# A change to a kernel

A Trainium2 kernel in raw Bass. Each change is traced through the code before it is run; then its result is given, and at the end why.

## The inputs

From the reference program:

~~~python
D_MODEL = 1024
BATCH = 1
SEQ = 128
DEPTH = 1
DEC_BATCH = 1
DEC_SEQ = 512
PAST_LEN = 128
GRID_W = 64
MIX_W = D_MODEL
LRU_W = MIX_W // 2
LRU_BLOCKS = 8
LRU_BS = LRU_W // LRU_BLOCKS
LRU_CONV = 4
LRU_PAD_L = 2
LRU_PAD_R = 1
RGLRU_C = 8.0
GLA_W = MIX_W - LRU_W
GLA_HEADS = 4
GLA_DV = GLA_W // GLA_HEADS
GLA_DK = GLA_DV // 2
GLA_QK = GLA_HEADS * GLA_DK
GLA_RANK = 16
GLA_TAU = 16.0
GLA_CHUNK = 64
N_GROUPS = 4
EXP_PER_GROUP = 4
N_EXPERTS = N_GROUPS * EXP_PER_GROUP
TOP_K_IN_GROUP = 2
D_EXPERT = 256
EPS = 1e-6
IN_SIZES = (LRU_W, LRU_W, GLA_QK, GLA_QK, GLA_W, GLA_W, 2 * GLA_RANK)
IN_SPLITS = tuple(int(s) for s in np.cumsum(IN_SIZES)[:-1])
IN_COLS = int(sum(IN_SIZES))
kernel_name = "hybrid_lru_gla_hmoe_diffusion_step"
~~~

The reference program's inputs, by name, type and shape:

~~~text
x_prompt: float32 [1, 128, 1024]
x_sample: float32 [1, 512, 1024]
state_lru: float32 [1, 1, 2, 512]
state_gla: float32 [1, 1, 2, 4, 64, 128]
c: float32 [1, 1024]
c_ctx: float32 [1024]
ada_w: float32 [1, 1024, 6144]
ada_b: float32 [1, 6144]
norm1_g: float32 [1, 1024]
w_in: float32 [1, 1024, 2592]
conv_w: float32 [1, 4, 512]
conv_b: float32 [1, 512]
lru_wr: float32 [1, 2, 8, 64, 64]
lru_br: float32 [1, 2, 512]
lru_wi: float32 [1, 2, 8, 64, 64]
lru_bi: float32 [1, 2, 512]
lru_lam: float32 [1, 2, 512]
gla_wg: float32 [1, 2, 16, 256]
gla_bg: float32 [1, 2, 256]
gla_norm_g: float32 [1, 128]
w_out: float32 [1, 1024, 1024]
norm2_g: float32 [1, 1024]
router_gw: float32 [1, 1024, 4]
router_gb: float32 [1, 4]
router_ew: float32 [1, 1024, 16]
router_eb: float32 [1, 16]
exp_w13: float32 [1, 16, 1024, 512]
exp_w2: float32 [1, 16, 256, 1024]
final_g: float32 [1024]
~~~

## The kernel

This version passes the check below. Parts that the changes do not touch are left out, as marked.

~~~python
from contextlib import ExitStack
import concourse.bass as bass
from concourse import mybir
F32 = mybir.dt.float32
I32 = mybir.dt.int32
U32 = mybir.dt.uint32
ALU = mybir.AluOpType
ACT = mybir.ActivationFunctionType
AX = mybir.AxisListType
P = 128
EPS = 1e-6
GRID_W = 64
CHUNK = 64
RGLRU_C = 8.0
GLA_TAU = 16.0
def hybrid_step(nc, x_prompt, x_sample, state_lru, state_gla, c, c_ctx, ada_w, ada_b, norm1_g, w_in,
# ... lines 17 to 19 left out
    D = x_sample.shape[2]
    NS = x_sample.shape[1]
    NP = x_prompt.shape[1]
    N = NS + NP
    KD = D // P
    NT = N // P
    ST = NS // P
    LW = lru_br.shape[2]
    LC = LW // P
    LB = lru_wr.shape[3]
    HEADS, DK, DV = state_gla.shape[3:]
    QK = HEADS * DK
# ... lines 32 to 34 left out
    SC = NS // CHUNK
    NG = router_gw.shape[2]
    NE = router_ew.shape[2]
    EG = NE // NG
    DE = exp_w2.shape[2]
    DC = DE // P
    NOV = 2 * N // P - 1
    NU = NE + NOV
    PAD = GRID_W + 3
    PADS = NS // GRID_W * PAD
    XLP = PADS + NP + 3
# ... lines 46 to 52 left out
    with ctx:
        def sb(name, shape, dt=F32):
            return ctx.enter_context(nc.sbuf_tensor(name, shape, dt))
        def sem(name):
            return ctx.enter_context(nc.semaphore(name))
        W_WORDS = KD * 512
        wring = sb("wring", [P, 3, W_WORDS])
        xres = sb("xres", [P, NT, D])
        mixT = sb("mixT", [P, KD, N])
# ... lines 62 to 64 left out
        gd = sb("gd", [P, N])
        TMPW = 12 * N + LC * XLP + LC * N + XLP + 16 * P
        tmp = sb("tmp", [P, TMPW])
# ... lines 68 to 100 left out
        rows = [[tmp[:, 0:D], tmp[:, D:2 * D], tmp[:, 4 * N:4 * N + D], tmp[:, 4 * N + D:4 * N + 2 * D]],
                [tmp[:, 10 * N:10 * N + D], tmp[:, 10 * N + D:10 * N + 2 * D], qk[:, 0:D], qk[:, D:2 * D]]]
        o0 = 14 * N
        h2 = tmp[:, o0:o0 + 2 * D].rearrange("p (b d) -> p b d", b=2)
        h2T = tmp[:, o0 + 2 * D:o0 + 4 * D].rearrange("p (b k n) -> p b k n", b=2, k=KD)
        mtmp = tmp[:, o0 + 4 * D:o0 + 5 * D]
# ... lines 107 to 112 left out
        gx = mix_flat[:, DC * D:DC * D + 2 * D].rearrange("p (b d) -> p b d", b=2)
# ... lines 114 to 117 left out
        aT = gd[:, 0:2 * DE].rearrange("p (b k n) -> p b k n", b=2, k=DC)
# ... lines 119 to 130 left out
        A2 = sb("A2", [P, 8, KD])
# ... lines 132 to 135 left out
        eps = sb("eps", [P, 1])
        zero = sb("zero", [P, P])
        ident = sb("ident", [P, P])
        ones = sb("ones", [P, P])
        before = sb("before", [P, P])
# ... lines 141 to 146 left out
        lfin_t = sb("lfin_t", [8, P])
        dec = sb("dec", [P, 4, NC])
# ... lines 149 to 169 stand in the diff
        tokid = sb("tokid", [P, NT])
        thresholds = sb("thresholds", [P, NT - 1])
        cnt = sb("cnt", [P, 6, NE])
        eidf = sb("eidf", [P, NOV + 1])
        eidi = sb("eidi", [P, NOV + 1], I32)
        slot_tok = sb("slot_tok", [P, NU], I32)
        slot_gate = sb("slot_gate", [P, NU])
        yidx = sb("yidx", [P, 2 * NT], I32)
# ... lines 178 to 180 left out
        ms = ctx.enter_context(nc.psum_tensor("ms", [P, 2, 512], F32))
        order = []
# ... lines 183 to 193 left out
        order += adaln(4, 5) + [("gd", "A")] + turned(4, 5) + [("k0", "A")]
        order += [(f"g{g}", "A") for g in range(4)] + [("k1", "A"), ("q0", "A")]
        order += gates_order(2) + gates_order(3) + [("q1", "A")] + adaln(6, 7)
        order += [("v0", "A")] + turned(6, 7) + [("v1", "A")] + adaln(8, 9)
        order += [("v2", "A")] + turned(8, 9) + [("v3", "A")] + adaln(10, 11) + [("v4", "A")] + turned(10, 11)
        for g in range(4):
            order += [(f"kT{g}", "A"), (f"at{g}0", "D"), (f"at{g}1", "D"), (f"og{g}", "A"), (f"kvA{g}", "D"), (f"kvB{g}", "D")]
        for t in range(4):
# ... lines 202 to 210 stand in the diff
        def product(name):
            return ps[:, place[name] % RING, :]
        wi = w_in[0].rearrange("(k p) n -> p k n", p=P)
        aw = ada_w[0].rearrange("(k p) n -> p k n", p=P)
        wo = w_out[0].rearrange("(k p) n -> p k n", p=P)
# ... lines 216 to 225 left out
        def weights(name):
            return wring[:, slot_of[name], :].rearrange("p (k n) -> p k n", k=KD)
# ... lines 228 to 234 left out
        consts = sem("consts")
# ... lines 236 to 241 left out
        product_ready = sem("product_ready")
        took = {"A": sem("act_took"), "D": sem("dve_took")}
        sums = sem("sums")
        roots = sem("roots")
# ... lines 246 to 264 left out
        rd_ready = sem("rd_ready")
        sg_in = sem("sg_in")
        att_ready = sem("att_ready")
        oroot = sem("oroot")
        rowsT = sem("rowsT")
# ... lines 270 to 275 stand in the diff
        lfin_ready = sem("lfin_ready")
        lfinT = sem("lfinT")
        lfin_t_out = sem("lfin_t_out")
        outs = sem("outs")
        logits_ready = sem("logits_ready")
        gexp = sem("gexp")
        gready = sem("gready")
        eexp = sem("eexp")
# ... lines 284 to 291 stand in the diff
        gx_in = [sem(f"gx_in{i}") for i in range(2)]
        x_turned = sem("x_turned")
        x_taken = sem("x_taken")
        hid = sem("hid")
        silu = sem("silu")
        act_ready = sem("act_ready")
        a_turned = sem("a_turned")
        a_taken = sem("a_taken")
        y_done = sem("y_done")
# ... lines 301 to 307 stand in the diff
        pair_sum = sem("pair_sum")
        ready_out = sem("ready_out")
# ... lines 310 to 312 left out
        at, off = [], 0
# ... lines 314 to 329 left out
        def wait_taken(eng, name):
            who, n = count(name)
            eng.wait_ge(took[who], n)
        def small_part(n):
            src, rows_n = sm_parts[n]
            if len(src.shape) == 2:
                src = src.rearrange("a (b n) -> (a b) n", n=P if rows_n > 1 else src.shape[-1])
# ... lines 337 to 469 left out
        def _(pool):
            n_chain = [0]
            def link(ins):
                n_chain[0] += 1
                ins.then_inc(pool_chain, 1)
                pool.wait_ge(pool_chain, n_chain[0])
# ... lines 476 to 515 left out
            def gather(u):
                b = u % 2
                if u >= 2:
                    pool.wait_ge(x_turned, u - 1)
# ... lines 520 to 533 stand in the diff
                        pool.wait_ge(ov["tok"], i + 1)
                        pool.sem_inc(ov_turns, 1)
                        pool.indirect_dma_start(gx[:, 0, :], None, h2_d[:, :],
                                                bass.IndirectOffsetOnAxis(ap=ov_tok[:, 0:1].bitcast(U32), axis=0)) \
                            .then_inc(ov["gx"], 16)
                        pool.wait_ge(ov["out"], (i + 1) * 16)
# ... lines 540 to 549 left out
        def _(act):
            A = nc.scalar.activation
            n_chain = [0]
            def chain(ins):
                n_chain[0] += 1
                ins.then_inc(act_chain, 1)
            def settle():
                act.wait_ge(act_chain, n_chain[0])
            def ready(name):
                act.wait_ge(product_ready, place[name] + 1)
                return product(name)
# ... lines 561 to 695 left out
            def take_yl(ch):
# ... lines 697 to 699 left out
                A(gd[:, :], ready(f"yl{ch}")[:, 0:N], ACT.Gelu_apprx_tanh).then_inc(took["A"], 1)
            wait_taken(act, "kvB3")
            for t in range(NT):
                src = ready(f"o{t}")
                for h in range(HEADS):
                    col = (h % 2) * 512 + (h // 2) * DV
                    chain(A(osq[:, h * DV:(h + 1) * DV], src[:, col:col + DV], ACT.Square, accum_out=orms[:, 0, t, h:h + 1]))
                settle()
# ... lines 708 to 729 stand in the diff
                    act.wait_ge(act_ready, u - 1)
                A(sact[:, u % 2, :], ms[:, u % 2, 0:DE], ACT.Silu).then_inc(silu, 1)
# ... lines 732 to 746 left out
            act.sem_inc(moe_done, 1)
            with act.If(n_over > 0):
                with act.Fori(0, NOV) as i:
                    with act.If(n_over > i):
                        act.wait_ge(ov["hid"], i + 1)
                        A(sact[:, 0, :], ms[:, 0, 0:DE], ACT.Silu).then_inc(ov["silu"], 1)
                        act.wait_ge(ov["y"], i + 1)
                        A(ysb[:, 0, :], ps[:, 2, :], ACT.Copy).then_inc(ov["yt"], 1)
                        act.wait_ge(ov["out"], (i + 1) * 16)
                        act.sem_inc(ov_turns, 1)
                    act.nop()
# ... lines 758 to 764 stand in the diff
            mm = nc.tensor.matmul
            def start(name):
                n = place[name]
                if n >= RING:
                    wait_taken(pe, order[n - RING][0])
                return product(name)
# ... lines 771 to 774 left out
            pe.wait_ge(consts, 1)
# ... lines 776 to 866 left out
            for g in range(4):
# ... lines 868 to 890 left out
                for name, chunks in ((f"kvA{g}", range(SC)), (f"kvB{g}", range(SC, NC))):
                    dst = start(name)
                    for cn in chunks:
                        half = slice((cn % 2) * CHUNK, (cn % 2 + 1) * CHUNK)
                        col = (cn % 2) * 512 + (cn - chunks[0]) // 2 * DV
# ... lines 896 to 906 left out
            def attend(t):
                dst = start(f"o{t}")
                cols = slice(t * P, (t + 1) * P)
                for h in range(HEADS):
                    tt, hh = h // 2, h % 2
# ... lines 912 to 926 left out
            def turn_o(t):
                dst = start(f"oT{t}")
                wait_taken(pe, f"o{t}")
                for h in range(HEADS):
                    i = nc.tensor.transpose(dst[:, h * P:(h + 1) * P], otok[:, t % 2, h * DV:(h + 1) * DV], ident[:, :])
                i.then_inc(product_ready, 1)
            for t in range(4):
                attend(t)
                wait_tile(pe, "yl", t)
                project(f"yl{t}", weights("yl"), t * P)
                if t:
# ... lines 938 to 991 stand in the diff
                if u:
                    pe.wait_ge(x_taken, u)
                for k in range(KD):
                    i = nc.tensor.transpose(ps[:, 0, k * P:(k + 1) * P], gx[:, b, k * P:(k + 1) * P], ident[:, :])
# ... lines 996 to 1013 left out
            def output(u):
# ... lines 1015 to 1017 left out
                for half in range(2):
                    if u:
                        pe.wait_ge(y_taken, 2 * u - 1 + half)
                    for k in range(DC):
# ... lines 1022 to 1028 stand in the diff
            hidden(1)
            for u in range(NE):
# ... lines 1031 to 1034 left out
                if u + 2 < NE:
                    hidden(u + 2)
# ... lines 1037 to 1042 stand in the diff
                        for k in range(KD):
                            m = nc.tensor.transpose(ps[:, 0, k * P:(k + 1) * P], gx[:, 0, k * P:(k + 1) * P], ident[:, :])
                        m.then_inc(ov["xT"], 1)
                        pe.wait_ge(ov["w"], (i + 1) * 32)
                        pe.wait_ge(ov["xg"], i + 1)
                        for k in range(KD):
                            m = mm(ms[:, 0, :], xgT[:, 0, k, :], e13[0][:, k, :], start=(k == 0), stop=(k == KD - 1))
                        m.then_inc(ov["hid"], 1)
                        pe.wait_ge(ov["act"], i + 1)
# ... lines 1052 to 1063 left out
            for n, t in enumerate(PE_SUMS):
                pe.wait_ge(yg_in[t], 32)
                for half in range(2):
                    cols = slice(half * 512, (half + 1) * 512)
# ... lines 1068 to 1071 left out
        def _(dve):
            V = nc.vector
            tt_, ts_, stt = V.tensor_tensor, V.tensor_scalar, V.scalar_tensor_tensor
            n_chain = [0]
            def chain(ins):
                n_chain[0] += 1
                ins.then_inc(dve_chain, 1)
            def settle():
                dve.wait_ge(dve_chain, n_chain[0])
            def link(ins):
                chain(ins)
                settle()
            def ready(name):
                dve.wait_ge(product_ready, place[name] + 1)
                return product(name)
# ... lines 1087 to 1111 left out
                V.tensor_reduce(mod[:, 4 * j:4 * j + 4, :], src, AX.X, ALU.add).then_inc(took["D"], 1)
# ... lines 1113 to 1279 left out
            def normed_o(t):
# ... lines 1281 to 1285 left out
                src = ready(f"o{t}").rearrange("p (b n) -> p b n", b=2)[:, :, 0:2 * DV].rearrange("p b (t n) -> p t b n", t=2)
                tt_(otok[:, t % 2, :].rearrange("p (t b n) -> p t b n", t=2, b=2), src, r, ALU.mult).then_inc(took["D"], 1)
            def gated_o(t):
                m = mixT[:, LC:, t * P:(t + 1) * P]
                stt(m, ready(f"oT{t}")[:, 0:512].rearrange("p (h n) -> p h n", h=HEADS), smT[:, GN:GN + 1], m,
                    ALU.mult, ALU.mult).then_inc(took["D"], 1)
            def gate_lru(ch):
                wait_taken(dve, f"yl{ch}")
                tt_(mixT[:, ch, :], mixT[:, ch, :], gd[:, :], ALU.mult).then_inc(yl_gated, 1)
            for t in range(NT):
                normed_o(t)
                if t < 4:
# ... lines 1298 to 1361 stand in the diff
                link(V.tensor_reduce(dst.rearrange("p (i t) -> p i t", i=2), oh_scr[:, :, :, :], AX.X, ALU.add))
            def across(row):
                return row.rearrange("p (a b e) -> p a b e", a=1, b=1).to_broadcast([P, 2, NT, NE])
            def full_units(dst, src, op, n, scr):
                m = NT - 1
# ... lines 1367 to 1412 stand in the diff
                    dve.wait_ge(hid, u - 1)
                V.tensor_copy(xgT[:, u % 2, :, :].rearrange("p k n -> p (k n)"), ps[:, 0, :]).then_inc(x_taken, 1)
            def activate(u):
                b = u % 2
                dve.wait_ge(silu, u + 1)
                if u >= 2:
                    dve.wait_ge(a_turned, u - 1)
                stt(act_sb[:, b, :], sact[:, b, :], slot_gate[:, u:u + 1], ms[:, b, DE:2 * DE], ALU.mult, ALU.mult).then_inc(act_ready, 1)
            def take_a(u):
                b = u % 2
                dve.wait_ge(a_turned, u + 1)
                if u >= 2:
                    dve.wait_ge(y_done, 2 * (u - 1))
# ... lines 1426 to 1431 stand in the diff
                take_a(u)
                if u + 2 < NE:
                    take_x(u + 2)
                    activate(u + 2)
# ... lines 1436 to 1441 stand in the diff
                        V.tensor_copy(ov_tok[:, :], slot_tok[:, bass.ds(i + NE, 1)]).then_inc(ov["tok"], 1)
                        dve.wait_ge(ov["tok"], i + 1)
                        dve.wait_ge(ov["xT"], i + 1)
                        V.tensor_copy(xgT[:, 0, :, :].rearrange("p k n -> p (k n)"), ps[:, 0, :]).then_inc(ov["xg"], 1)
                        dve.wait_ge(ov["silu"], i + 1)
                        stt(act_sb[:, 0, :], sact[:, 0, :], ov_gate[:, :], ms[:, 0, DE:2 * DE], ALU.mult, ALU.mult).then_inc(ov["act"], 1)
                        dve.wait_ge(ov["aT"], i + 1)
                        V.tensor_copy(aT[:, 0, :, :].rearrange("p k n -> p (k n)"), ps[:, 1, 0:DE]).then_inc(ov["at"], 1)
                        dve.wait_ge(ov["out"], (i + 1) * 16)
# ... lines 1451 to 1453 left out
            def add_experts(t):
                seq = 0 if t < ST else 1
# ... lines 1456 to 1495 left out
~~~

## The check

Each version is built for the chip and then run in the instruction-level simulator with its race detector on. The run must end, and the outputs must be finite and agree with the reference within bounds. A version can fail by a data race, a semaphore race, a deadlock, NaN or inf, wrong values, a read of memory that it has not written, or a refusal by the build. The simulator fills memory that was never written with NaN and refuses most reads of bytes that still belong to an earlier tile. The race detector takes semaphore waits and drains, with what follows from them, as order. Queue order serves between TensorE's matmuls and transposes, except in the row-tile case below; on another engine it does not order a compute instruction's write after an earlier compute instruction's read, whatever the distance. It also counts as data races, when nothing orders them, two engines on one PSUM bank and 32-partition quadrant, reads included; two matmuls from different row tiles of one tiling mode into one bank and quadrant; and two Pool instructions in which different Q7 cores both read or both write the same 16 partitions, the cores being counted from each operand's start partition. A wait on an engine's compute instruction covers its earlier compute instructions. Most reads of SBUF or PSUM bytes last written under another tensor's name are refused, padding included.

## Change 1, to the kernel above

~~~diff
--- before.py
+++ after.py
@@ -149,21 +149,28 @@
         st = sb("st", [P, 4, NT])
         rw = sb("rw", [P, KD, NG + NE])
         rbias = sb("rbias", [P, NG + NE])
-        free = [0]
-        def scratch_of(a, b):
-            w = tmp[:, free[0]:free[0] + a * b]
-            free[0] += a * b
-            assert free[0] <= 4 * N + D
-            return w.rearrange("p (a b) -> p a b", a=a)
+        spaces = {"mid": [4 * N + 2 * D, 10 * N], "end": [14 * N + 5 * D, TMPW]}
+        def scratch_of(a, b, space="end"):
+            lo, hi = spaces[space]
+            assert lo + a * b <= hi
+            spaces[space][0] += a * b
+            return tmp[:, lo:lo + a * b].rearrange("p (a b) -> p a b", a=a)
+        sel_a = scratch_of(2 * NT, P, "mid").rearrange("p (i t) n -> p i t n", i=2)
+        rwA = scratch_of(2 * KD, NG + NE, "mid").rearrange("p (s k) n -> p s k n", s=2)
+        cb = scratch_of(2, NG + NE, "mid")
+        shifted = scratch_of(2, NG + NE, "mid")
         lg = scratch_of(NT, NG + NE)
         r4 = scratch_of(8, NT * NG).rearrange("p a (t e) -> p a t e", t=NT)
-        r16 = scratch_of(4, NT * NE).rearrange("p a (t e) -> p a t e", t=NT)
-        sel_a = scratch_of(2 * NT, P)
-        sel_b = scratch_of(2 * NT, 2 * NU)
+        r16 = scratch_of(3, NT * NE).rearrange("p a (t e) -> p a t e", t=NT)
+        csum = scratch_of(NT, NE)
+        tok_sel = scratch_of(2, NT * NE).rearrange("p a (t e) -> p a t e", t=NT)
+        gate_sel = scratch_of(2, NT * NE).rearrange("p a (t e) -> p a t e", t=NT)
         oh_scr = scratch_of(2, NT * NE).rearrange("p a (t e) -> p a t e", t=NT)
         th_scr = scratch_of(NE, NT - 1)
         rt2 = scratch_of(6, 2 * NT)
         eid_c = scratch_of(NOV, NE)
+        ov_sel_a = tmp[:, 14 * N:14 * N + 2 * NT * P].rearrange("p (n q) -> p n q", n=2 * NT)
+        ov_sel_b = tmp[:, 14 * N + 2 * NT * P:14 * N + 2 * NT * (P + 2 * NOV)].rearrange("p (n q) -> p n q", n=2 * NT)
         rt = sb("rt", [P, 8, NT])
         w4 = sb("w4", [P, NG])
         numbers = sb("numbers", [P, P])
@@ -202,9 +209,7 @@
             order += [(f"o{t}", "D"), (f"yl{t}", "A")] + [(f"oT{t - 1}", "D")] * (t > 0)
         order += [("o4", "D"), ("oT3", "D")]
         for t in range(NT):
-            order += [(f"mx{t}", "D")] + [(f"oT{NT - 1}", "D")] * (t == 0)
-            if t:
-                order += [(f"hh{t - 1}", "A")]
+            order += [(f"hh{t - 1}", "A")] * (t > 0) + [(f"mx{t}", "D")] + [(f"oT{NT - 1}", "D")] * (t == 0)
         order += [(f"hh{NT - 1}", "A")]
         place = {name: n for n, (name, _) in enumerate(order)}
         RING = 3
@@ -270,6 +275,14 @@
         rows_t_out = sem("rows_t_out")
         rows_out = sem("rows_out")
         rows_in = [sem(f"rows_in{i}") for i in range(2)]
+        mx_half = sem("mx_half")
+        x1_half = sem("x1_half")
+        turned_half = sem("turned_half")
+        rows_half = sem("rows_half")
+        router_ready = sem("router_ready")
+        shift_terms = sem("shift_terms")
+        shift_sums = sem("shift_sums")
+        h2_scaled = sem("h2_scaled")
         h2_ready = sem("h2_ready")
         h2_out = [sem(f"h2_out{i}") for i in range(2)]
         zrow_out = sem("zrow_out")
@@ -284,8 +297,11 @@
         eready = sem("eready")
         choice = sem("choice")
         ranks = sem("ranks")
-        onehots = sem("onehots")
+        placed = sem("placed")
         tables = sem("tables")
+        gates_placed = sem("gates_placed")
+        gate_table = sem("gate_table")
+        totals_ready = sem("totals_ready")
         routed = sem("routed")
         e13_in = [sem(f"e13_in{i}") for i in range(4)]
         e2_in = [sem(f"e2_in{i}") for i in range(4)]
@@ -301,7 +317,7 @@
         y_taken = sem("y_taken")
         y_out = [sem(f"y_out{i}") for i in range(2)]
         moe_done = sem("moe_done")
-        ov = {n: sem("ov_" + n) for n in ("tok", "w", "gx", "xT", "xg", "hid", "silu", "act", "aT", "at", "y", "yt", "out", "sc")}
+        ov = {n: sem("ov_" + n) for n in ("tok", "w", "gx", "xT", "xg", "hid", "silu", "act", "aT", "at", "y", "yt", "out", "sel", "tab")}
         ov_turns = sem("ov_turns")
         yg_in = [sem(f"yg_in{t}") for t in range(NT)]
         fg_in = sem("fg_in")
@@ -520,14 +536,17 @@
                 pool.indirect_dma_start(gx[:, b, :], None, h2_d[:, :],
                                         bass.IndirectOffsetOnAxis(ap=slot_tok[:, u:u + 1].bitcast(U32), axis=0)) \
                     .then_inc(gx_in[b], 16)
+            for t in range(NT):
+                pool.wait_ge(h2_scaled, t + 1)
+                nc.gpsimd.tensor_tensor(h2[:, t % 2, :], h2[:, t % 2, :], rows[0 if t < ST else 1][2], ALU.add).then_inc(h2_ready, 1)
             pool.wait_ge(routed, 1)
             for i in range(2):
                 pool.wait_ge(h2_out[i], 16 * ((NT - i + 1) // 2))
             pool.wait_ge(zrow_out, 16 * (1 + NOV))
             for u in range(NE):
                 gather(u)
+            pool.wait_ge(moe_done, 1)
             n_over = pool.value_load(eidi[0:1, NOV:NOV + 1], min_val=0, max_val=NOV)
-            pool.wait_ge(moe_done, 1)
             with pool.If(n_over > 0):
                 with pool.Fori(0, NOV) as i:
                     with pool.If(n_over > i):
@@ -708,22 +727,38 @@
                 A(orms[:, 1, t, :], orms[:, 0, t, :], ACT.Sqrt, bias=eps[:, 0:1], scale=1 / DV).then_inc(oroot, 1)
                 if t < 4:
                     take_yl(t)
-            def take_rows(t):
-                if t >= 2:
+            def take_rows(t, half):
+                if t >= 2 and half == 0:
                     act.wait_ge(logits_ready, t - 1)
-                A(h2T[:, t % 2, :, :].rearrange("p k n -> p (k n)"), ready(f"hh{t}"), ACT.Copy).then_inc(took["A"], 1)
+                dst = h2T[:, t % 2, 4 * half:4 * half + 4, :].rearrange("p k n -> p (k n)")
+                if half == 0:
+                    act.wait_ge(turned_half, t + 1)
+                    A(dst, product(f"hh{t}")[:, 0:512], ACT.Copy).then_inc(rows_half, 1)
+                else:
+                    A(dst, ready(f"hh{t}")[:, 512:D], ACT.Copy).then_inc(took["A"], 1)
+            def square(t, half):
+                act.wait_ge(x1_half, 2 * t + half + 1)
+                cols = slice(512 * half, 512 * half + 512)
+                chain(A(gd[:, 0:512], xres[:, t, cols], ACT.Square, accum_out=st[:, 1 + 2 * half, t:t + 1]))
+                if half == 0:
+                    settle()
+                    chain(A(st[:, 0, t:t + 1], st[:, 1, t:t + 1], ACT.Identity, bias=eps[:, 0:1], scale=1 / D))
             for t in range(NT):
                 if t:
-                    take_rows(t - 1)
-                act.wait_ge(rd_ready, t + 1)
-                A(mtmp, xres[:, t, :], ACT.Square, accum_out=st[:, 3, t:t + 1]).then_inc(sums, 1)
-                act.wait_ge(sums, 2 + t)
-                A(rt[:, 1, t:t + 1], st[:, 3, t:t + 1], ACT.Sqrt, bias=eps[:, 0:1], scale=1 / D).then_inc(roots, 1)
-            take_rows(NT - 1)
+                    take_rows(t - 1, 0)
+                    take_rows(t - 1, 1)
+                square(t, 0)
+                if t == NT - 1:
+                    take_rows(t, 0)
+                square(t, 1)
+                if t == NT - 1:
+                    take_rows(t, 1)
+                settle()
+                A(rt[:, 1, t:t + 1], st[:, 3, t:t + 1], ACT.Sqrt, bias=st[:, 0, t:t + 1], scale=1 / D).then_inc(roots, 1)
             act.wait_ge(gready, 1)
             A(r4[:, 1, :, :], r4[:, 0, :, :], ACT.Exp).then_inc(gexp, 1)
             act.wait_ge(eready, 1)
-            A(r4[:, 4, :, :], r4[:, 3, :, :], ACT.Exp).then_inc(eexp, 1)
+            A(rt[:, 0, :], rt[:, 7, :], ACT.Exp).then_inc(eexp, 1)
             def silu_of(u):
                 act.wait_ge(hid, u + 1)
                 if u >= 2:
@@ -758,7 +793,7 @@
             for t in range(NT):
                 act.wait_ge(rd_ready, NT + t + 1)
                 A(yg[:, 2 * t + 1, :], xres[:, t, :], ACT.Square, accum_out=st[:, 0, t:t + 1]).then_inc(sums, 1)
-                act.wait_ge(sums, 2 + NT + t)
+                act.wait_ge(sums, 2 + t)
                 A(st[:, 2, t:t + 1], st[:, 0, t:t + 1], ACT.Sqrt, bias=eps[:, 0:1], scale=1 / D).then_inc(roots, 1)
         @block.tensor
         def _(pe):
@@ -938,54 +973,86 @@
                     turn_o(t - 1)
             attend(4)
             turn_o(3)
-            def turn_rows(t):
-                pe.wait_ge(h2_ready, t + 1)
+            def turn_rows(t, half):
+                pe.wait_ge(x1_half, 2 * t + half + 1)
                 dst = start(f"hh{t}")
-                for k in range(KD):
-                    i = nc.tensor.transpose(dst[:, k * P:(k + 1) * P], h2[:, t % 2, k * P:(k + 1) * P], ident[:, :])
-                i.then_inc(product_ready, 1)
-            def router(t):
-                wait_taken(pe, f"hh{t}")
-                for k in range(KD):
-                    i = mm(ms[:, 0, t * (NG + NE):(t + 1) * (NG + NE)], h2T[:, t % 2, k, :], rw[:, k, :],
-                           start=(k == 0), stop=(k == KD - 1))
-                i.then_inc(logits_ready, 1)
+                for k in range(4 * half, 4 * half + 4):
+                    i = nc.tensor.transpose(dst[:, k * P:(k + 1) * P], xres[:, t, k * P:(k + 1) * P], ident[:, :])
+                i.then_inc(product_ready if half else turned_half, 1)
+            def router(t, half):
+                if half:
+                    wait_taken(pe, f"hh{t}")
+                else:
+                    pe.wait_ge(rows_half, t + 1)
+                for k in range(4 * half, 4 * half + 4):
+                    i = mm(ms[:, 0, t * (NG + NE):(t + 1) * (NG + NE)], h2T[:, t % 2, k, :], rwA[:, 0 if t < ST else 1, k, :],
+                           start=(k == 0), stop=(k == KD - 1), skip_group_check=True)
+                if half:
+                    i.then_inc(logits_ready, 1)
+            def rank(t):
+                pe.wait_ge(choice, t + 1)
+                dst = ms[:, 1, 128 + t * NE:128 + (t + 1) * NE]
+                i = mm(dst, before[:, :], r16[:, 2, t, :], start=True, stop=(t == 0), skip_group_check=True)
+                if t:
+                    i = mm(dst, ones[:, :], csum[:, t - 1, :], start=False, stop=True, skip_group_check=True)
+                i.then_inc(ranks, 1)
+            def table(t):
+                pe.wait_ge(placed, t + 1)
+                for n in range(2):
+                    i = mm(ms[:, 0, 128:128 + NE], sel_a[:, n, t, :], tok_sel[:, n, t, :], start=(t == 0 and n == 0),
+                           stop=(t == NT - 1 and n == 1), skip_group_check=True)
+                if t == NT - 1:
+                    i.then_inc(tables, 1)
             wait_piece(pe, "wo0")
             wait_piece(pe, "wo1")
             pe.wait_ge(rows_t_out, 1)
             pe.wait_ge(lfin_t_out, 1)
             pe.wait_ge(yl_gated, LC)
+            def mix(t, half, ks):
+                w = weights(f"wo{half}")
+                for k in ks:
+                    i = mm(product(f"mx{t}")[:, half * 512:(half + 1) * 512], mixT[:, k, t * P:(t + 1) * P], w[:, k, :],
+                           start=(k == 0), stop=(k == KD - 1))
+                return i
             for t in range(NT):
                 wait_taken(pe, f"oT{t}")
-                dst = start(f"mx{t}")
-                for half in range(2):
-                    w = weights(f"wo{half}")
-                    for k in range(KD):
-                        i = mm(dst[:, half * 512:(half + 1) * 512], mixT[:, k, t * P:(t + 1) * P], w[:, k, :],
-                               start=(k == 0), stop=(k == KD - 1))
-                i.then_inc(product_ready, 1)
+                start(f"mx{t}")
+                mix(t, 0, range(0, 4))
+                if t:
+                    turn_rows(t - 1, 0)
+                    turn_rows(t - 1, 1)
+                if t >= 2:
+                    table(t - 2)
+                mix(t, 0, range(4, KD)).then_inc(mx_half, 1)
+                if t == 0:
+                    pe.wait_ge(shift_terms, 1)
+                    mm(ms[:, 1, 0:2 * (NG + NE)], ones[:, :], shifted[:, :, :].rearrange("p s n -> p (s n)"), start=True, stop=True) \
+                        .then_inc(shift_sums, 1)
+                if t:
+                    pe.wait_ge(router_ready, 1)
+                    router(t - 1, 0)
+                    router(t - 1, 1)
+                mix(t, 1, range(0, 6))
+                if t:
+                    rank(t - 1)
+                if t == NT - 1:
+                    turn_rows(t, 0)
+                mix(t, 1, range(6, KD)).then_inc(product_ready, 1)
                 if t == 0:
                     turn_o(NT - 1)
-                if t:
-                    turn_rows(t - 1)
-                if t >= 2:
-                    router(t - 2)
-            router(NT - 2)
-            turn_rows(NT - 1)
-            router(NT - 1)
-            pe.wait_ge(choice, 1)
-            pe.wait_ge(consts, 3)
-            chosen = r16[:, 2, :, :]
-            flat = chosen.rearrange("p t e -> p (t e)")
-            mm(ms[:, 1, 128:128 + NT * NE], before[:, :], flat, start=True, stop=False, skip_group_check=True)
-            for back in range(1, NT):
-                mm(ms[:, 1, 128 + back * NE:128 + NT * NE], ones[:, :], flat[:, 0:(NT - back) * NE], start=False,
-                   stop=(back == NT - 1), skip_group_check=True)
-            mm(ms[:, 1, 256:256 + NT * NE], ones[:, :], flat, start=True, stop=True, skip_group_check=True).then_inc(ranks, 1)
-            pe.wait_ge(onehots, 1)
+            router(NT - 1, 0)
+            table(NT - 2)
+            turn_rows(NT - 1, 1)
+            router(NT - 1, 1)
+            rank(NT - 1)
+            table(NT - 1)
+            mm(ms[:, 1, 256:256 + NE], ones[:, :], csum[:, NT - 1, :], start=True, stop=True, skip_group_check=True) \
+                .then_inc(totals_ready, 1)
+            pe.wait_ge(gates_placed, 1)
             for n in range(2 * NT):
-                i = mm(ms[:, 0, 128:128 + 2 * NU], sel_a[:, n, :], sel_b[:, n, :], start=(n == 0), stop=(n == 2 * NT - 1))
-            i.then_inc(tables, 1)
+                i = mm(ms[:, 0, 160:160 + NE], sel_a[:, n // NT, n % NT, :], gate_sel[:, n // NT, n % NT, :], start=(n == 0),
+                       stop=(n == 2 * NT - 1), skip_group_check=True)
+            i.then_inc(gate_table, 1)
             def turn_x(u):
                 b = u % 2
                 pe.wait_ge(gx_in[b], 16 * (u // 2 + 1))
@@ -1022,7 +1089,6 @@
                         i = mm(ps[:, 2, half * 512:(half + 1) * 512], aT[:, b, k, :], e2[u % 4][:, k, half * 512:(half + 1) * 512],
                                start=(k == 0), stop=(k == DC - 1))
                     i.then_inc(y_done, 1)
-            pe.wait_ge(routed, 1)
             turn_x(0)
             hidden(0)
             turn_x(1)
@@ -1037,6 +1103,10 @@
             pe.wait_ge(moe_done, 1)
             n_over = pe.value_load(eidi[0:1, NOV:NOV + 1], min_val=0, max_val=NOV)
             with pe.If(n_over > 0):
+                pe.wait_ge(ov["sel"], 1)
+                for n in range(2 * NT):
+                    m = mm(ms[:, 1, 0:2 * NOV], ov_sel_a[:, n, :], ov_sel_b[:, n, :], start=(n == 0), stop=(n == 2 * NT - 1))
+                m.then_inc(ov["tab"], 1)
                 with pe.Fori(0, NOV) as i:
                     with pe.If(n_over > i):
                         pe.wait_ge(ov["gx"], (i + 1) * 16)
@@ -1298,64 +1368,111 @@
                     gate_lru(t)
                 if t:
                     gated_o(t - 1)
-            for t in range(NT):
+            shift_scr = lg[:, :, :].rearrange("p t n -> p (t n)")
+            rwn = rw[:, :, :].rearrange("p k n -> p n k")
+            for s in range(2):
+                link(tt_(rwA[:, s, :, :].rearrange("p k n -> p n k"), rwn,
+                         A2[:, 4 * s + 2:4 * s + 3, :].to_broadcast([P, NG + NE, KD]), ALU.mult))
+                i = V.tensor_reduce(shifted[:, s, :], rwA[:, s, :, :].rearrange("p k n -> p n k"), AX.X, ALU.add)
+                if s == 0:
+                    chain(i)
+            i.then_inc(shift_terms, 1)
+            dve.wait_ge(shift_terms, 1)
+            for s in range(2):
+                i = tt_(rwA[:, s, :, :].rearrange("p k n -> p n k"), rwn,
+                        A2[:, 4 * s + 1:4 * s + 2, :].to_broadcast([P, NG + NE, KD]), ALU.mult)
+                if s == 0:
+                    chain(i)
+            i.then_inc(router_ready, 1)
+            def residual(t, half):
                 seq = 0 if t < ST else 1
-                dve.wait_ge(rows_in[seq], 16 * 4)
-                if t:
-                    dve.wait_ge(sums, 1 + t)
-                stt(mtmp, ready(f"mx{t}"), 1.0, rows[seq][0], ALU.mult, ALU.mult).then_inc(took["D"], 1)
-                wait_taken(dve, f"mx{t}")
-                if t == 0:
-                    gated_o(NT - 1)
-                tt_(xres[:, t, :], xres[:, t, :], mtmp, ALU.add).then_inc(rd_ready, 1)
+                cols = slice(512 * half, 512 * half + 512)
+                if half == 0:
+                    dve.wait_ge(rows_in[seq], 16 * 4)
+                    dve.wait_ge(mx_half, t + 1)
+                    link(tt_(mtmp[:, cols], product(f"mx{t}")[:, cols], rows[seq][0][:, cols], ALU.mult))
+                else:
+                    tt_(mtmp[:, cols], ready(f"mx{t}")[:, cols], rows[seq][0][:, cols], ALU.mult).then_inc(took["D"], 1)
+                    wait_taken(dve, f"mx{t}")
+                    if t == 0:
+                        gated_o(NT - 1)
+                tt_(xres[:, t, cols], xres[:, t, cols], mtmp[:, cols], ALU.add).then_inc(x1_half, 1)
+            def normed_rows(t):
+                seq = 0 if t < ST else 1
                 dve.wait_ge(roots, 2 + t)
                 link(V.reciprocal(rt[:, 2, t:t + 1], rt[:, 1, t:t + 1]))
                 if t >= 2:
                     dve.wait_ge(h2_out[t % 2], 16 * (t // 2))
-                    wait_taken(dve, f"hh{t - 2}")
-                link(stt(h2[:, t % 2, :], xres[:, t, :], rt[:, 2, t:t + 1], rows[seq][1], ALU.mult, ALU.mult))
-                tt_(h2[:, t % 2, :], h2[:, t % 2, :], rows[seq][2], ALU.add).then_inc(h2_ready, 1)
-            dve.wait_ge(logits_ready, NT)
-            lgv = ms[:, 0, 0:NT * (NG + NE)].rearrange("p (t e) -> p t e", t=NT)
-            b20 = rbias[:, :].rearrange("p (a e) -> p a e", a=1).to_broadcast([P, NT, NG + NE])
-            link(tt_(lg[:, :, :], lgv, b20, ALU.add))
+                dve.wait_ge(x1_half, 2 * t + 2)
+                stt(h2[:, t % 2, :], xres[:, t, :], rt[:, 2, t:t + 1], rows[seq][1], ALU.mult, ALU.mult).then_inc(h2_scaled, 1)
             def bc(ap, n):
                 return ap.rearrange("p (t a) -> p t a", a=1).to_broadcast([P, NT, n])
-            w4b = w4[:, :].rearrange("p (a e) -> p a e", a=1).to_broadcast([P, NT, NG])
             def first_max(dst, src, mx, scratch):
+                top = rt[:, 6, 0:1]
                 link(V.tensor_reduce(mx, src, AX.X, ALU.max))
-                link(tt_(scratch, src, bc(mx, NG), ALU.is_equal))
-                link(tt_(scratch, scratch, w4b, ALU.mult))
-                link(V.tensor_reduce(rt[:, 7, :], scratch, AX.X, ALU.max))
-                link(tt_(dst, scratch, bc(rt[:, 7, :], NG), ALU.is_equal))
-            first_max(r4[:, 2, :, :], lg[:, :, 0:NG], rt[:, 3, :], r4[:, 1, :, :])
+                link(stt(scratch, src, mx, w4[:, :], ALU.is_equal, ALU.mult))
+                link(V.tensor_reduce(top, scratch, AX.X, ALU.max))
+                link(ts_(dst, scratch, top, None, ALU.is_equal))
+            def by_group(ap):
+                return ap.rearrange("p (g e) -> p g e", g=NG)
+            def choose(t):
+                seq = 0 if t < ST else 1
+                dve.wait_ge(logits_ready, t + 1)
+                link(stt(lg[:, t, :], ms[:, 0, t * (NG + NE):(t + 1) * (NG + NE)], rt[:, 2, t:t + 1], cb[:, seq, :], ALU.mult, ALU.add))
+                first_max(r4[:, 2, t, :], lg[:, t, 0:NG], rt[:, 3, t:t + 1], r4[:, 7, t, :])
+                group = r4[:, 2, t, :].rearrange("p (g a) -> p g a", a=1).to_broadcast([P, NG, EG])
+                link(tt_(by_group(oh_scr[:, 0, t, :]), by_group(lg[:, t, NG:]), group, ALU.mult))
+                le = r4[:, 3, t, :]
+                link(V.tensor_reduce(le, oh_scr[:, 0, t, :].rearrange("p (g e) -> p e g", g=NG), AX.X, ALU.add))
+                first_max(r4[:, 5, t, :], le, rt[:, 4, t:t + 1], r4[:, 7, t, :])
+                link(stt(r4[:, 4, t, :], r4[:, 5, t, :], -3.0e38, le, ALU.mult, ALU.add))
+                first_max(r4[:, 6, t, :], r4[:, 4, t, :], rt[:, 5, t:t + 1], r4[:, 7, t, :])
+                pair = r4[:, 5:7, t, :].rearrange("p i (a e) -> p i a e", a=1).to_broadcast([P, 2, NG, EG])
+                link(tt_(r16[:, 0:2, t, :].rearrange("p i (g e) -> p i g e", g=NG), pair,
+                         r4[:, 2, t, :].rearrange("p (i g a) -> p i g a", i=1, a=1).to_broadcast([P, 2, NG, EG]), ALU.mult))
+                tt_(r16[:, 2, t, :], r16[:, 0, t, :], r16[:, 1, t, :], ALU.add).then_inc(choice, 1)
+                chain(ts_(tok_sel[:, :, t, :], r16[:, 0:2, t, :], tokid[:, t:t + 1], None, ALU.mult))
+                dve.wait_ge(choice, t + 1)
+                if t:
+                    chain(tt_(csum[:, t, :], csum[:, t - 1, :], r16[:, 2, t, :], ALU.add))
+                else:
+                    chain(V.tensor_copy(csum[:, 0, :], r16[:, 2, 0, :]))
+            rank, number, base, beyond, pos, unit = (rt2[:, n, :] for n in range(6))
+            def put(t):
+                dve.wait_ge(ranks, t + 1)
+                rk = ms[:, 1, 128 + t * NE:128 + (t + 1) * NE].rearrange("p (a e) -> p a e", a=1).to_broadcast([P, 2, NE])
+                link(tt_(oh_scr[:, :, t, :], r16[:, 0:2, t, :], rk, ALU.mult))
+                mine = rank.rearrange("p (i t) -> p t i", i=2)[:, t, :]
+                link(V.tensor_reduce(mine, oh_scr[:, :, t, :], AX.X, ALU.add))
+                tt_(sel_a[:, :, t, :], numbers[:, :].rearrange("p (a n) -> p a n", a=1).to_broadcast([P, 2, P]),
+                    mine.rearrange("p (i a) -> p i a", a=1).to_broadcast([P, 2, P]), ALU.is_equal).then_inc(placed, 1)
+            dve.wait_ge(consts, 3)
+            for t in range(NT):
+                residual(t, 0)
+                if t == 0:
+                    dve.wait_ge(shift_sums, 1)
+                    link(tt_(cb[:, :, :], ms[:, 1, 0:2 * (NG + NE)].rearrange("p (s n) -> p s n", s=2),
+                             rbias[:, :].rearrange("p (a e) -> p a e", a=1).to_broadcast([P, 2, NG + NE]), ALU.add))
+                if t:
+                    choose(t - 1)
+                    put(t - 1)
+                residual(t, 1)
+                normed_rows(t)
+            choose(NT - 1)
+            put(NT - 1)
             tt_(r4[:, 0, :, :], lg[:, :, 0:NG], bc(rt[:, 3, :], NG), ALU.subtract).then_inc(gready, 1)
-            le = lg[:, :, NG:]
-            def by_group(ap):
-                return ap.rearrange("p t (g e) -> p t g e", g=NG)
-            group = r4[:, 2, :, :].rearrange("p t (g a) -> p t g a", a=1).to_broadcast([P, NT, NG, EG])
-            def outer(dst, e4):
-                link(tt_(by_group(dst), e4.rearrange("p t (a e) -> p t a e", a=1).to_broadcast([P, NT, NG, EG]), group, ALU.mult))
-            link(tt_(by_group(r16[:, 0, :, :]), by_group(le), group, ALU.mult))
-            link(V.tensor_reduce(r4[:, 5, :, :], r16[:, 0, :, :].rearrange("p t (g e) -> p t e g", g=NG), AX.X, ALU.add))
-            link(V.tensor_reduce(rt[:, 4, :], r4[:, 5, :, :], AX.X, ALU.max))
-            tt_(r4[:, 3, :, :], r4[:, 5, :, :], bc(rt[:, 4, :], EG), ALU.subtract).then_inc(eready, 1)
+            tt_(rt[:, 7, :], rt[:, 5, :], rt[:, 4, :], ALU.subtract).then_inc(eready, 1)
+            dve.wait_ge(tables, 1)
+            ts_(slot_tok[:, 0:NE], ms[:, 0, 128:128 + NE], float(N), None, ALU.add).then_inc(routed, 1)
             dve.wait_ge(gexp, 1)
+            dve.wait_ge(eexp, 1)
             link(V.tensor_reduce(rt[:, 5, :], r4[:, 1, :, :], AX.X, ALU.add))
-            link(V.reciprocal(rt[:, 5, :], rt[:, 5, :]))
-            dve.wait_ge(eexp, 1)
-            ex = r4[:, 4, :, :]
-            first_max(r4[:, 5, :, :], ex, rt[:, 0, :], r4[:, 7, :, :])
-            link(stt(ex, r4[:, 5, :, :], -2.0, ex, ALU.mult, ALU.add))
-            first_max(r4[:, 6, :, :], ex, rt[:, 1, :], r4[:, 7, :, :])
-            link(tt_(rt[:, 2, :], rt[:, 0, :], rt[:, 1, :], ALU.add))
-            link(V.reciprocal(rt[:, 2, :], rt[:, 2, :]))
+            link(ts_(rt[:, 2, :], rt[:, 0, :], 1.0, None, ALU.add))
             link(tt_(rt[:, 2, :], rt[:, 2, :], rt[:, 5, :], ALU.mult))
-            for i2 in range(2):
-                chain(tt_(rt[:, i2, :], rt[:, i2, :], rt[:, 2, :], ALU.mult))
-            outer(r16[:, 0, :, :], r4[:, 5, :, :])
-            outer(r16[:, 1, :, :], r4[:, 6, :, :])
-            tt_(r16[:, 2, :, :], r16[:, 0, :, :], r16[:, 1, :, :], ALU.add).then_inc(choice, 1)
+            link(V.reciprocal(rt[:, 6, :], rt[:, 2, :]))
+            link(tt_(rt[:, 7, :], rt[:, 6, :], rt[:, 0, :], ALU.mult))
+            gates_of = rt[:, 6:8, :].rearrange("p i (t a) -> p i t a", a=1).to_broadcast([P, 2, NT, NE])
+            tt_(gate_sel[:, :, :, :], r16[:, 0:2, :, :], gates_of, ALU.mult).then_inc(gates_placed, 1)
             oh = r16[:, 0:2, :, :]
             def pick(dst, what):
                 link(tt_(oh_scr[:, :, :, :], oh, what, ALU.mult))
@@ -1367,46 +1484,30 @@
                 link(tt_(scr, src.rearrange("p (n a) -> p n a", a=1).to_broadcast([P, n, m]),
                          thresholds[:, :].rearrange("p (a m) -> p a m", a=1).to_broadcast([P, n, m]), op))
                 link(V.tensor_reduce(dst, scr, AX.X, ALU.add))
-            pick(rt2[:, 1, :], across(numbers[:, 0:NE]))
-            dve.wait_ge(ranks, 1)
-            totals = ms[:, 1, 256:256 + NT * NE].rearrange("p (t e) -> p e t", t=NT)
-            link(V.tensor_reduce(cnt[:, 0, :], totals, AX.X, ALU.add))
-            full_units(cnt[:, 1, :], cnt[:, 0, :], ALU.is_gt, NE, th_scr[:, 0:NE, :])
-            link(V.tensor_tensor_scan(cnt[:, 2, :], ones[:, 0:NE], cnt[:, 1, :], 0.0, ALU.mult, ALU.add))
-            link(stt(cnt[:, 3, :], cnt[:, 2, :], float(NE - 1), cnt[:, 1, :], ALU.add, ALU.subtract))
-            rk = ms[:, 1, 128:128 + NT * NE].rearrange("p (a t e) -> p a t e", a=1, t=NT).to_broadcast([P, 2, NT, NE])
-            rank, number, base, beyond, pos, unit = (rt2[:, n, :] for n in range(6))
-            pick(rank, rk)
-            pick(base, across(cnt[:, 3, :]))
-            full_units(beyond, rank, ALU.is_ge, 2 * NT, th_scr[:, 0:2 * NT, :])
-            link(stt(pos, beyond, -float(P), rank, ALU.mult, ALU.add))
-            link(tt_(base, base, beyond, ALU.add))
-            link(tt_(base, base, number, ALU.subtract))
-            link(stt(base, beyond, 1.0, base, ALU.min, ALU.mult))
-            link(tt_(unit, number, base, ALU.add))
-            def each(col, n):
-                return col.rearrange("p (c a) -> p c a", a=1).to_broadcast([P, 2 * NT, n])
-            def rows_of(row, n):
-                return row.rearrange("p (a n) -> p a n", a=1).to_broadcast([P, 2 * NT, n])
-            link(tt_(sel_a[:, :, :], rows_of(numbers[:, :], P), each(pos, P), ALU.is_equal))
-            link(tt_(sel_b[:, :, NU:2 * NU], rows_of(numbers[:, 0:NU], NU), each(unit, NU), ALU.is_equal))
-            tok = tokid[:, :].rearrange("p (a t b) -> p a t b", a=1, b=1).to_broadcast([P, 2, NT, NU])
-            link(tt_(sel_b[:, :, 0:NU].rearrange("p (i t) u -> p i t u", i=2), sel_b[:, :, NU:2 * NU].rearrange("p (i t) u -> p i t u", i=2), tok, ALU.mult))
-            gates_of = rt[:, 0:2, :].rearrange("p i t -> p (i t)")
-            tt_(sel_b[:, :, NU:2 * NU], sel_b[:, :, NU:2 * NU], each(gates_of, NU), ALU.mult).then_inc(onehots, 1)
-            link(stt(rank, unit, float(P), pos, ALU.mult, ALU.add))
-            chain(V.tensor_copy(yidx[:, :], rank))
-            link(tt_(eid_c[:, :, :], cnt[:, 2, :].rearrange("p (a e) -> p a e", a=1).to_broadcast([P, NOV, NE]),
-                     numbers[:, 0:NOV].rearrange("p (n a) -> p n a", a=1).to_broadcast([P, NOV, NE]), ALU.is_le))
-            link(V.tensor_reduce(eidf[:, 0:NOV], eid_c[:, :, :], AX.X, ALU.add))
-            link(ts_(eidf[:, 0:NOV], eidf[:, 0:NOV], float(NE - 1), None, ALU.min))
-            link(V.tensor_copy(eidf[:, NOV:NOV + 1], cnt[:, 2, NE - 1:NE]))
-            chain(V.tensor_copy(eidi[:, :], eidf[:, :]))
-            dve.wait_ge(tables, 1)
-            chain(ts_(slot_tok[:, :], ms[:, 0, 128:128 + NU], float(N), None, ALU.add))
-            settle()
-            V.tensor_copy(slot_gate[:, :], ms[:, 0, 128 + NU:128 + 2 * NU]).then_inc(routed, 1)
-            dve.wait_ge(routed, 1)
+            dve.wait_ge(totals_ready, 1)
+            link(V.tensor_copy(cnt[:, 0, :], ms[:, 1, 256:256 + NE]))
+            dve.wait_ge(gate_table, 1)
+            chain(V.tensor_copy(slot_gate[:, 0:NE], ms[:, 0, 160:160 + NE]))
+            def count_units():
+                pick(number, across(numbers[:, 0:NE]))
+                full_units(cnt[:, 1, :], cnt[:, 0, :], ALU.is_gt, NE, th_scr[:, 0:NE, :])
+                link(V.tensor_tensor_scan(cnt[:, 2, :], ones[:, 0:NE], cnt[:, 1, :], 0.0, ALU.mult, ALU.add))
+                link(stt(cnt[:, 3, :], cnt[:, 2, :], float(NE - 1), cnt[:, 1, :], ALU.add, ALU.subtract))
+                pick(base, across(cnt[:, 3, :]))
+                full_units(beyond, rank, ALU.is_ge, 2 * NT, th_scr[:, 0:2 * NT, :])
+                link(stt(pos, beyond, -float(P), rank, ALU.mult, ALU.add))
+                link(tt_(base, base, beyond, ALU.add))
+                link(tt_(base, base, number, ALU.subtract))
+                link(stt(base, beyond, 1.0, base, ALU.min, ALU.mult))
+                link(tt_(unit, number, base, ALU.add))
+                link(stt(number, unit, float(P), pos, ALU.mult, ALU.add))
+                chain(V.tensor_copy(yidx[:, :], number))
+                link(tt_(eid_c[:, :, :], cnt[:, 2, :].rearrange("p (a e) -> p a e", a=1).to_broadcast([P, NOV, NE]),
+                         numbers[:, 0:NOV].rearrange("p (n a) -> p n a", a=1).to_broadcast([P, NOV, NE]), ALU.is_le))
+                link(V.tensor_reduce(eidf[:, 0:NOV], eid_c[:, :, :], AX.X, ALU.add))
+                link(ts_(eidf[:, 0:NOV], eidf[:, 0:NOV], float(NE - 1), None, ALU.min))
+                link(V.tensor_copy(eidf[:, NOV:NOV + 1], cnt[:, 2, NE - 1:NE]))
+                link(V.tensor_copy(eidi[:, :], eidf[:, :]))
             def take_x(u):
                 dve.wait_ge(x_turned, u + 1)
                 if u >= 2:
@@ -1426,6 +1527,7 @@
                 V.tensor_copy(aT[:, b, :, :].rearrange("p k n -> p (k n)"), ps[:, 1, 0:DE]).then_inc(a_taken, 1)
             take_x(0)
             take_x(1)
+            count_units()
             activate(0)
             activate(1)
             for u in range(NE):
@@ -1436,6 +1538,20 @@
             dve.wait_ge(moe_done, 1)
             n_over = dve.value_load(eidi[0:1, NOV:NOV + 1], min_val=0, max_val=NOV)
             with dve.If(n_over > 0):
+                def each(col, n):
+                    return col.rearrange("p (c a) -> p c a", a=1).to_broadcast([P, 2 * NT, n])
+                def rows_of(row, n):
+                    return row.rearrange("p (a n) -> p a n", a=1).to_broadcast([P, 2 * NT, n])
+                chain(tt_(ov_sel_a[:, :, :], rows_of(numbers[:, :], P), each(pos, P), ALU.is_equal))
+                link(tt_(ov_sel_b[:, :, NOV:2 * NOV], rows_of(numbers[:, NE:NU], NOV), each(unit, NOV), ALU.is_equal))
+                tok = tokid[:, :].rearrange("p (a t b) -> p a t b", a=1, b=1).to_broadcast([P, 2, NT, NOV])
+                link(tt_(ov_sel_b[:, :, 0:NOV].rearrange("p (i t) u -> p i t u", i=2),
+                         ov_sel_b[:, :, NOV:2 * NOV].rearrange("p (i t) u -> p i t u", i=2), tok, ALU.mult))
+                tt_(ov_sel_b[:, :, NOV:2 * NOV], ov_sel_b[:, :, NOV:2 * NOV], each(rt[:, 6:8, :].rearrange("p i t -> p (i t)"), NOV),
+                    ALU.mult).then_inc(ov["sel"], 1)
+                dve.wait_ge(ov["tab"], 1)
+                chain(ts_(slot_tok[:, NE:NU], ms[:, 1, 0:NOV], float(N), None, ALU.add))
+                link(V.tensor_copy(slot_gate[:, NE:NU], ms[:, 1, NOV:2 * NOV]))
                 with dve.Fori(0, NOV) as i:
                     with dve.If(n_over > i):
                         V.tensor_copy(ov_gate[:, :], slot_gate[:, bass.ds(i + NE, 1)])
~~~

### Trace

1. Hunks in order.
- Scratch: regions "mid" [4N+2D, 10N) and "end" [14N+5D, TMPW); new `rwA`, `cb`, `shifted`, `csum`, `tok_sel`, `gate_sel`, overflow aliases.
- Ring order: `hh{t-1}` now precedes `mx{t}`.
- Semaphores: halves, `placed`, `tables`, `gate_table`, `totals_ready` and others.
- Pool: the `h2` add moves here; `value_load` follows `moe_done`.
- ACT: halved `take_rows` and `square`; `sums` count reduced.
- PE: `router`, `rank`, `table` interleaved with `mix` in `ms` banks 0 and 1; the `routed` wait goes.
- DVE: router weights, per-tile `choose` and `put`, late `count_units`, overflow tables on demand.

2. Sizes: N=640, D=1024, NT=5, NE=16, NG+NE=20, NOV=9, NU=25. "mid" is 4608..6400, 1792 words; 1280+320+40+40=1680 fits. XLP=536+128+3=667, so TMPW=7680+2668+2560+667+2048=15623. "end" starts at 14080 with 1543 words; 100+160+240+80+160+160+160+64+60+144=1328 fits. Both asserts hold. Earlier aliases of "mid" are partly left out, so nothing is concluded about them.

3. Ring. Let mx0 be place a. Then oT4=a+1, hh0=a+2, mx1=a+3, hh1=a+4, mx2=a+5, up to mx4=a+9, hh4=a+10. PE completes hh0 inside trip 1 before `mix(1,1,range(6,KD))`, so `product_ready` rises in the listed order. `start("mx2")` waits for hh0, taken by ACT at trip 1. `start("hh1")` waits for oT4, taken in `residual(0,1)`. `start("hh4")` waits for mx3, already taken. No count goes wrong.

4. Does a cycle arise? Trip 4 on PE: mx half 0 gives `mx_half`=5; DVE's `residual(4,0)` gives `x1_half`=9; `router(3)` gives `logits_ready`=4; `choose(3)` gives `choice`=4, which `rank(3)` needs; `turn_rows(4,0)` needs `x1_half`=9, already due. Then `product_ready` frees `residual(4,1)`, `x1_half`=10, and `square(4,1)`. ACT runs `take_rows(4,0)` between the squares, needing `turned_half`=5, which PE issued before. In a middle trip, t=2, `table(0)` needs `placed`>=1, from `put(0)` in DVE trip 1. No cycle appears.

5. Bank conflicts on `ms`. Bank 0 is read by `choose(t-1)` after `logits_ready`. PE's next bank-0 write is `table(t-1)` behind `placed`, or for the last tile `router(4,0)`, behind `rank(3)`'s wait `choice`>=4. `choice` follows the linked read. Bank 1: `put` reads after `ranks`, and the next `rank` waits on a later `choice`. `cb` reads the shift sums before `choice`=1, which `rank(0)` awaits. The totals matmul follows `table(4)`'s wait on `placed`=5. Halves of `mx` and `hh` are 512 fp32, separate banks. These close.

6. Accumulation in bank 0. Could one group's start disturb another? The router has `start=(k == 0)` per tile on columns 0..99. The table sum over all tiles has `start=(t == 0 and n == 0)` on columns 128..143 and stays open until t=4, n=1. The Trainium skill's PSUM page states that a starting matmul clears the written bits of the whole 2 KiB bank over the quadrants it writes, while data stays, and that a later matmul without start overwrites where the bit is clear. Both outputs span 128 partitions, so they share every quadrant.

7. PE's bank-0 sequence by hand, in program order (matmuls start and complete in order):
- trip 1: `router(0)`.
- trip 2: `table(0)`, n=0 starts, n=1 adds; T0 held. Then `router(1)` with k=0 start clears the bits of columns 128..143.
- trip 3: `table(1)`, n=0 without start: bit clear, overwrites T0; n=1 adds. Then `router(2)` clears.
- trip 4: `table(2)` overwrites T1; `router(3)` clears.
- after: `router(4,0)` clears; `table(3)` overwrites T2 and sets bits; `router(4,1)` has no start and adds properly; `table(4)` adds to T3.
The final columns hold T3+T4 only. `skip_group_check=True` alters no written bit on the chip.

8. Consumer: `ts_(slot_tok[:, 0:NE], ms[:, 0, 128:128 + NE], float(N), None, ALU.add)`. Any slot whose token lies in tiles 0..2 reads 0 and becomes 640, the row after the last token. So 384 of 640 tokens are not gathered to their experts' slots. Whatever that row holds (the name `zrow_out` suggests zeros), the expert result for those tokens is not theirs. The index stays at or below N, so no out-of-bounds access follows. The values stay finite.

9. The other groups. `rank(t)` opens and closes its two matmuls adjacent to each other in bank 1; no start falls between. The gate table's start at columns 160.. clears bits but keeps the token data; DVE has read it anyway, since `gates_placed` follows linked operations issued after the `slot_tok` read. The gate group is contiguous, so gates are complete.

10. The removed `pe.wait_ge(routed, 1)`: `turn_x(0)` waits on `gx_in`, whose gather follows `routed`, so `ps` is free. `take_x(0)` follows the `slot_gate` read on DVE, and its `x_taken` covers it; the wait in `hidden` is left out. `activate(0)` reads `slot_gate` after the links of `count_units`, which cover the chained copy.

11. ACT: `gd[:, 0:512]` is rewritten only after `settle()`; `st` rows 0, 1, 3 are settled before `Sqrt`. `sums` drops five increments and its wait becomes 2+t, consistent. Pool's `h2` add uses SBUF only, legal for it, and waits for `h2_scaled`. DVE rewrites `h2` after `h2_out`. The load wait for `rw` before DVE's `rwA` build is in left-out lines, so nothing rests on it.

12. Weighing: no printed race or cycle was found; the unseen wait for `rw` and unseen aliases of "mid" remain. The interleaved starts in bank 0 lose the token table of tiles 0 to 2 on every schedule, since all those matmuls are on one in-order queue. The PSUM page warns that such a loss raises no error and shows only in the numbers. The forecast is finite but wrong outputs.

Verdict before the run: it gives wrong values (chance of passing: 4 in 100).

### Result

The version deadlocked.

~~~text
DeadlockException: Deadlock detected!
simulate(): machine quiescent with 29 timeline(s) still parked — deadlock:
  core 0 I-1079: parked on SemWait { wait: SyncWait { sync_type: semaphore, id: 147, ant_name: Some("rd_ready"), wait_mode: sem_ge_imm, wait_value: Some(6), wait_reg: None }, receive_overhead_ns: 8 }
  core 0 I-306: parked on SemWait { wait: SyncWait { sync_type: semaphore, id: 230, ant_name: Some("ready_out"), wait_mode: sem_ge_imm, wait_value: Some(1), wait_reg: None }, receive_overhead_ns: 0 }
  core 0 I-3962: parked on SemWait { wait: SyncWait { sync_type: semaphore, id: 129, ant_name: Some("dve_chain"), wait_mode: sem_ge_imm, wait_value: Some(290), wait_reg: None }, receive_overhead_ns: 7 }
[cut]
~~~

## Trying a fix

The first line is ACT's `act.wait_ge(rd_ready, NT + t + 1)` at t=0, value 6. The old residual loop supplied five counts with `.then_inc(rd_ready, 1)`; the change moved that addition to `x1_half`, so they are missing. The third line, `dve_chain` at 290, very likely belongs to DVE's tail: five `chain`/`link` calls now stand inside `with dve.If(n_over > 0)`. Building raises `n_chain` by five always, but a skipped branch adds nothing, so the next `settle` cannot pass. `ready_out` likely follows from these; the message is cut. A repair can supply five `rd_ready` counts, and counts for the branch that stay inside it. Counting each reciprocal keeps every later threshold, left-out ones included; `ov["sel"]` serves the branch. Steps 6 to 8 already give the lost token table, mended by one start in bank 0.

~~~diff
--- before.py
+++ after.py
@@ -987,5 +987,5 @@
                 for k in range(4 * half, 4 * half + 4):
                     i = mm(ms[:, 0, t * (NG + NE):(t + 1) * (NG + NE)], h2T[:, t % 2, k, :], rwA[:, 0 if t < ST else 1, k, :],
-                           start=(k == 0), stop=(k == KD - 1), skip_group_check=True)
+                           start=(t == 0 and k == 0), stop=(k == KD - 1), skip_group_check=True)
                 if half:
                     i.then_inc(logits_ready, 1)
@@ -1000,5 +1000,5 @@
                 pe.wait_ge(placed, t + 1)
                 for n in range(2):
-                    i = mm(ms[:, 0, 128:128 + NE], sel_a[:, n, t, :], tok_sel[:, n, t, :], start=(t == 0 and n == 0),
+                    i = mm(ms[:, 0, 128:128 + NE], sel_a[:, n, t, :], tok_sel[:, n, t, :], start=False,
                            stop=(t == NT - 1 and n == 1), skip_group_check=True)
                 if t == NT - 1:
@@ -1104,5 +1104,5 @@
             n_over = pe.value_load(eidi[0:1, NOV:NOV + 1], min_val=0, max_val=NOV)
             with pe.If(n_over > 0):
-                pe.wait_ge(ov["sel"], 1)
+                pe.wait_ge(ov["sel"], 4)
                 for n in range(2 * NT):
                     m = mm(ms[:, 1, 0:2 * NOV], ov_sel_a[:, n, :], ov_sel_b[:, n, :], start=(n == 0), stop=(n == 2 * NT - 1))
@@ -1401,5 +1401,6 @@
                 seq = 0 if t < ST else 1
                 dve.wait_ge(roots, 2 + t)
-                link(V.reciprocal(rt[:, 2, t:t + 1], rt[:, 1, t:t + 1]))
+                V.reciprocal(rt[:, 2, t:t + 1], rt[:, 1, t:t + 1]).then_inc(rd_ready, 1)
+                dve.wait_ge(rd_ready, t + 1)
                 if t >= 2:
                     dve.wait_ge(h2_out[t % 2], 16 * (t // 2))
@@ -1543,14 +1544,17 @@
                 def rows_of(row, n):
                     return row.rearrange("p (a n) -> p a n", a=1).to_broadcast([P, 2 * NT, n])
-                chain(tt_(ov_sel_a[:, :, :], rows_of(numbers[:, :], P), each(pos, P), ALU.is_equal))
-                link(tt_(ov_sel_b[:, :, NOV:2 * NOV], rows_of(numbers[:, NE:NU], NOV), each(unit, NOV), ALU.is_equal))
+                tt_(ov_sel_a[:, :, :], rows_of(numbers[:, :], P), each(pos, P), ALU.is_equal).then_inc(ov["sel"], 1)
+                tt_(ov_sel_b[:, :, NOV:2 * NOV], rows_of(numbers[:, NE:NU], NOV), each(unit, NOV), ALU.is_equal).then_inc(ov["sel"], 1)
+                dve.wait_ge(ov["sel"], 2)
                 tok = tokid[:, :].rearrange("p (a t b) -> p a t b", a=1, b=1).to_broadcast([P, 2, NT, NOV])
-                link(tt_(ov_sel_b[:, :, 0:NOV].rearrange("p (i t) u -> p i t u", i=2),
-                         ov_sel_b[:, :, NOV:2 * NOV].rearrange("p (i t) u -> p i t u", i=2), tok, ALU.mult))
+                tt_(ov_sel_b[:, :, 0:NOV].rearrange("p (i t) u -> p i t u", i=2),
+                    ov_sel_b[:, :, NOV:2 * NOV].rearrange("p (i t) u -> p i t u", i=2), tok, ALU.mult).then_inc(ov["sel"], 1)
+                dve.wait_ge(ov["sel"], 3)
                 tt_(ov_sel_b[:, :, NOV:2 * NOV], ov_sel_b[:, :, NOV:2 * NOV], each(rt[:, 6:8, :].rearrange("p i t -> p (i t)"), NOV),
                     ALU.mult).then_inc(ov["sel"], 1)
                 dve.wait_ge(ov["tab"], 1)
-                chain(ts_(slot_tok[:, NE:NU], ms[:, 1, 0:NOV], float(N), None, ALU.add))
-                link(V.tensor_copy(slot_gate[:, NE:NU], ms[:, 1, NOV:2 * NOV]))
+                ts_(slot_tok[:, NE:NU], ms[:, 1, 0:NOV], float(N), None, ALU.add).then_inc(ov["sel"], 1)
+                V.tensor_copy(slot_gate[:, NE:NU], ms[:, 1, NOV:2 * NOV]).then_inc(ov["sel"], 1)
+                dve.wait_ge(ov["sel"], 6)
                 with dve.Fori(0, NOV) as i:
                     with dve.If(n_over > i):
~~~

`rd_ready` regains its five counts, each after the finished residual row, and the skipped branch no longer leaves `dve_chain` five short. In bank 0 the single start clears every column once, so each router tile and the token table overwrite first and add afterwards. The new counts run to 4 for PE and 6 for DVE. Left-out waits, aliases of "mid" or a race that the deadlock hid could still fail the run; these keep the chance moderate. Chance of passing: 72 in 100.

The patched version passed the check.

The run confirms that the three mended places together pass the check; the patched version was not run on a chip. It does not show which hunk was needed, nor whether the overflow branch ran, so the 4 and 6 on `ov["sel"]` are not proven alone. The patch cures the fault: missing counts are supplied, and no overlap or part of the change is given up. Lowering ACT's wait to `t + 1` is another place, if the left-out DVE lines hold no wait that needs the old counts.

## Why change 1 failed

The deciding rule comes from the code: a semaphore wait needs increments that are actually executed. The Trainium skill's page on debugging hangs names unsatisfiable waits as a cause, so a chip would hang too. On `rd_ready` it always would, if the left-out tail of DVE adds one count per tile, as ACT's wait implies. On `dve_chain` it would whenever the branch is skipped; that the wait for 290 stands after the branch is inferred, since its line is left out. Before the change each residual addition counted on `rd_ready`, and the slot tables were built outside any runtime branch.

The trace in hindsight. Step 11 recounted `sums` ("drops five increments and its wait becomes 2+t") but not `rd_ready`, although its surviving wait is a context line beside that very `sums` edit. Step 4 looked for cycles only in the tile loop, and step 12's "no printed race or cycle was found" took that as enough. No step visited the new `chain` and `link` calls under `dve.If`, although the printed definition increments `n_chain[0]` whether or not the branch runs. So the forecast of step 12, finite but wrong outputs, did not hold: the run never ended.

The fault of steps 6 to 8 is real by the PSUM page: each router start from tile 1 on clears the bits of the open token sum. It was not run to its numbers, since the hang came first. The patched version does not have it: bank 0 keeps only the start of the first router matmul until the token table has been read, so nothing clears the open sum.

To carry over. When a rewritten loop drops or renames a `then_inc`, recount every remaining wait on the old semaphore, in later phases too. When instructions move under a runtime `If`, check that no wait after the branch needs counts that only the branch adds, even where a counter kept at build time includes them.
